# A change to a kernel

A Trainium2 kernel in raw Bass. Each change is traced through the code before it is run; then its result is given, and at the end why.

## The inputs

From the reference program:

~~~python
D_MODEL = 1024
BATCH = 1
SEQ = 256
DEPTH = 2
CHUNK = 64
Q_BLOCK = 128
MEM_LEN = 256
BRANCH_W = D_MODEL // 2
HEAD_DIM = 64
D_RNN = BRANCH_W
RNN_BLOCKS = 8
RNN_BLOCK_W = D_RNN // RNN_BLOCKS
CONV_W = 4
RG_C = 8.0
DSA_HEADS = BRANCH_W // HEAD_DIM
DSA_LATENT = 128
IDX_HEADS = 8
IDX_DIM = 64
TOPK_MAX = 256
FOX_HEADS = BRANCH_W // HEAD_DIM
MEM_HEADS = 4
MEM_HEAD_DIM = 128
NUM_BUCKETS = 32
MAX_DISTANCE = 128
D_FF = 2816
N_BRANCH = 3
EPS = 1e-6
NEG = -1e30
IN_SPLITS = (D_RNN, D_RNN,
             DSA_HEADS * HEAD_DIM, DSA_LATENT, IDX_HEADS * IDX_DIM, IDX_DIM, IDX_HEADS,
             FOX_HEADS * HEAD_DIM, FOX_HEADS * HEAD_DIM, FOX_HEADS * HEAD_DIM, FOX_HEADS,
             D_MODEL, D_MODEL, D_MODEL)
D_IN = sum(IN_SPLITS)
kernel_name = 'hybrid_chunk_causal_rglru_dsa_fox_block'
~~~

The reference program's inputs, by name, type and shape:

~~~text
x: float32 [1, 256, 1024]
mem: float32 [1, 256, 1024]
ffn1_norm: float32 [2, 1024]
ffn1_w_gu: float32 [2, 1024, 5632]
ffn1_w_down: float32 [2, 2816, 1024]
mix_norm: float32 [2, 1024]
w_in: float32 [2, 1024, 6864]
conv_w: float32 [2, 4, 512]
conv_b: float32 [2, 512]
rg_wa: float32 [2, 8, 64, 64]
rg_ba: float32 [2, 512]
rg_wx: float32 [2, 8, 64, 64]
rg_bx: float32 [2, 512]
rg_lambda: float32 [2, 512]
kv_norm: float32 [2, 128]
w_uk: float32 [2, 8, 64, 128]
w_uv: float32 [2, 8, 128, 64]
forget_bias: float32 [2, 8]
w_branch: float32 [2, 3, 512, 1024]
w_out: float32 [2, 1024, 1024]
xattn_norm: float32 [2, 1024]
mem_norm: float32 [2, 1024]
w_mq: float32 [2, 1024, 512]
w_mkv: float32 [2, 1024, 1024]
w_mo: float32 [2, 512, 1024]
ffn2_norm: float32 [2, 1024]
ffn2_w_gu: float32 [2, 1024, 5632]
ffn2_w_down: float32 [2, 2816, 1024]
t5_bias: float32 [32, 8]
final_norm: float32 [1024]
~~~

## The kernel

This version passes the check below. Parts that the changes do not touch are left out, as marked.

~~~python
from contextlib import ExitStack
import numpy as np
import concourse.bass as bass
from concourse import mybir
F32 = mybir.dt.float32
F32R = mybir.dt.float32r
ACT = mybir.ActivationFunctionType
ALU = mybir.AluOpType
AX_X = mybir.AxisListType.X
P = 128
SEQ = 256
D = 1024
KT = D // P
TT = SEQ // P
DEPTH = 2
D_FF = 2816
FT = D_FF // P
PAIRS = FT // 2
BW = 512
BT = BW // P
HD = 64
# ... lines 22 to 31 left out
UC = 2048
HALF = UC // 2
RING = 3
# ... lines 35 to 37 left out
T5_PAIR = 4
# ... lines 39 to 44 left out
SUMS_OF = (4, 4, 2, 4, 4, 4)
# ... lines 46 to 52 left out
IDX_SLOTS = 8
MEM_SLOTS = 4
def slot_of(k):
# ... lines 56 to 61 stand in the diff
        self.uses = [0, 0, 0, 0]
        self.job_of = {}
        self.sum_no = {}
        self.last_sums = []
        self.turn = 0
        for st, n in (("ffn1", 0), ("ffn2", 3)):
# ... lines 68 to 80 stand in the diff
        if bank is None:
            bank = self.turn = (self.turn + 1) % 4
        self.jobs[name] = len(self.jobs)
        self.bank[name], self.use[name] = bank, self.uses[bank]
        self.uses[bank] += 1
    def acc_job(self, name):
        self.jobs[name] = len(self.jobs)
    def unit(self, name):
        self.units[name] = len(self.units)
    def sum(self, name, last):
        if last:
            self.last_sums.append(name)
        else:
# ... lines 94 to 100 stand in the diff
            self.job((name, 0))
            self.job((name, 1))
            self.job_of[name] = (name, 1)
        else:
            self.job(name)
# ... lines 106 to 163 left out
PLAN = Plan()
UNITS = len(PLAN.units)
ROUNDS = UNITS // RING
JOBS = len(PLAN.jobs)
# ... lines 168 to 181 left out
def block_kernel(nc, t, out):
    ctx = ExitStack()
    with ctx:
        place = {}
        floor = 16512
        def at(name, shape, dtype=F32, over=None, skip=0):
            nbytes = 4 * int(np.prod(shape[1:]))
            if over is None:
                start = at.top
                at.top += (nbytes + 31) // 32 * 32
            else:
                start = place[over] + skip
            place[name] = start
            return nc.alloc_sbuf_tensor_at(name, shape, dtype, offset=start)
        at.top = floor
        raw = at("raw", [P, RING, UC])
# ... lines 198 to 206 stand in the diff
        fox_bias = at("fox_bias", [P, HEADS, SEQ], over="mem_x")
        mrg_lo = at("mrg_lo", [P, KT, SEQ], F32R, over="mem_x")
        xr = at("xr", [P, BT, SEQ + CONV_W])
# ... lines 210 to 218 left out
        o_hi0, o_lo0, o_hi1, o_lo1 = (at(name, [P, BT, SEQ], F32R) for name in ("o_hi0", "o_lo0", "o_hi1", "o_lo1"))
# ... lines 220 to 237 left out
        h_s = at("h_s", [P, 2, SEQ], over="lg")
        h_f = at("h_f", [P, 2, SEQ], over="lg", skip=2048)
        h_hi = at("h_hi", [P, 2, SEQ], F32R, over="pt")
# ... lines 241 to 246 stand in the diff
        f_l = at("f_l", [HEADS, SEQ], over="gate", skip=1024)
        f_cum = at("f_cum", [HEADS, SEQ], over="gate", skip=2048)
        ones8 = at("ones8", [HEADS, SEQ], over="gate", skip=3072)
        brow = at("brow", [HEADS, SEQ + P], over="gate")
        tab = at("tab", [HEADS, BUCKETS], over="gate", skip=2048)
# ... lines 252 to 280 left out
        work = ctx.enter_context(nc.psum_tensor("work", [P, 4, 512], F32))
        acc = ctx.enter_context(nc.psum_tensor("acc", [P, TT, D], F32))
        brow_dram = nc.dram_tensor("brow_dram", (HEADS, SEQ + P), F32)
        rows_dram = nc.dram_tensor("rows_dram", (HEADS, ROWS, SEQ + P), F32)
        cum_dram = nc.dram_tensor("cum_dram", (HEADS, SEQ), F32)
        def sem(name):
            return ctx.enter_context(nc.semaphore(name))
        landed = [sem(f"landed{c}") for c in range(RING)]
        up_landed = [sem(f"up_landed{c}") for c in range(2)]
        misc_landed = sem("misc_landed")
        hi_ready = sem("hi_ready")
        lo_ready = sem("lo_ready")
        sum_used = sem("sum_used")
        bank_free = [sem(f"bank_free{b}") for b in range(4)]
        job_done = sem("job_done")
        acc_done = sem("acc_done")
        x_ready = sem("x_ready")
        x_in = [sem(f"x_in{tt}") for tt in range(TT)]
        gains_landed = sem("gains_landed")
        consts_landed = sem("consts_landed")
        params_landed = sem("params_landed")
# ... lines 302 to 308 stand in the diff
        consts_ready = sem("consts_ready")
        vec_ready = sem("vec_ready")
# ... lines 311 to 346 left out
        def wait_done(eng, l, name):
            eng.wait_ge(job_done, l * JOBS + PLAN.jobs[name] + 1)
        def wait_free(eng, l, name):
            b = PLAN.bank[name]
            eng.wait_ge(bank_free[b], l * PLAN.uses[b] + PLAN.use[name] + 1)
# ... lines 352 to 357 stand in the diff
                need[PLAN.bank[name]] = max(need.get(PLAN.bank[name], 0), PLAN.use[name] + 2)
            if free is not None:
                need[PLAN.bank[free]] = max(need.get(PLAN.bank[free], 0), PLAN.use[free] + 1)
            for b in sorted(need):
                eng.wait_ge(bank_free[b], l * PLAN.uses[b] + need[b])
        def bank_of(name):
            return bank_free[PLAN.bank[name]]
# ... lines 365 to 382 stand in the diff
                left()
# ... lines 384 to 390 stand in the diff
            eng.tensor_tensor(halves(w_lo, slot, kind, part), halves(raw, slot, kind, part),
                              halves(w_hi, slot, kind, part).bitcast(F32), ALU.subtract).then_inc(lo_ready, 1)
        def wait_sum(eng, l, name, more=0):
            eng.wait_ge(sum_used, l * PLAN.sums + more + PLAN.sum_no[name])
        def wait_left(eng, l, name):
            if name in PLAN.last_sums:
                eng.wait_ge(acc_done, l * 16 + 4 * (PLAN.last_sums.index(name) + 1))
            elif name in PLAN.sum_no:
                wait_sum(eng, l, name, 1)
            else:
                wait_done(eng, l, PLAN.job_of[name])
# ... lines 402 to 417 stand in the diff
            def load(l, u, src, dst=None):
                slot, turn, u0 = u
                sp.wait_ge(lo_ready, l * (2 * UNITS) + u0 * 2 + 2)
                sp.dma_start(dst if dst is not None else raw[:, slot, :], src).then_inc(landed[slot], 16)
            def cols(l, w, first, n, k0=0, kn=KT):
                return w[bass.ds(l, 1)].rearrange("o (k p) n -> p (o k) n", p=P)[:, k0:k0 + kn, first:first + n]
            def dst(u, kn, n=None):
                return raw[:, u[0], :].rearrange("p (k n) -> p k n", k=kn)
# ... lines 426 to 442 stand in the diff
            def branch(l, name, b, half):
                u = unit(name)
                src = t["w_branch"][bass.ds(l, 1), b].rearrange("o (k p) n -> p (o k) n", p=P)
                load(l, u, src[:, :, half * 512:half * 512 + 512], dst(u, BT))
# ... lines 447 to 455 left out
            for tt in range(TT):
                sp.dma_start(x[:, tt, :], t["x"][0].rearrange("(a p) d -> p a d", p=P)[:, tt, :]).then_inc(x_in[tt], 16)
# ... lines 458 to 507 left out
        def _(g):
# ... lines 509 to 523 left out
            def power(l, n, tt, diagonal=True):
                step = (SUMS_OF + SUMS_OF[:1])[n] // TT
                g.wait_ge(ssq_ready, l * SSQ + (sum(SUMS_OF[:n]) + step * (tt + 1)))
# ... lines 527 to 534 left out
                if diagonal:
                    g.drain()
                    e = g.tensor_scalar(diag[:, tt, :], ident[:], rstd[:, tt:tt + 1], None, ALU.mult)
                e.then_inc(rstd_ready, 1)
# ... lines 539 to 545 stand in the diff
             .then_inc(rows_stored, 16)
            g.wait_ge(rows_stored, 16)
# ... lines 548 to 557 left out
        def _(a):
            def squares(l, st):
                for b in range(2 * TT):
                    a.wait_ge(x_ready, l * 16 + (4 * st + b + 1))
# ... lines 562 to 568 left out
            def norm_his(l, n):
                a.wait_ge(gain_ready, l + 1)
                for k in range(KT):
                    norm_hi(l, n, k, act_hi, ("nt", n, k // 2))
            def copy_out(l, name, dst, src=None, scale=1.0):
# ... lines 574 to 616 stand in the diff
                    if j >= 2:
                        wait_evac(a, l, ("b" + kind[1] + "0", j % 2))
                    elif kind != "ga":
                        wait_evac(a, l, ("ba1" if kind == "gc" else "bc1", j % 2))
                    wait_done(a, l, name)
                    a.activation(gate[:, j % 2, :, :], ps2(name), ACT.Tanh, scale=0.5).then_inc(bank_of(name), 1)
                elif kind in ("qb", "qc", "kc"):
                    dst = {"qb": qb, "qc": qc, "kc": kc}[kind]
                    copy_out(l, name, dst[:, 2 * j:2 * j + 2, :])
                elif kind == "vc":
                    copy_out(l, name, vc[:, :, 256 * j:256 * j + 256])
                elif kind == "mk":
# ... lines 629 to 640 stand in the diff
            a.dma_start(tab[:], t["t5_bias"].rearrange("b h -> h b"), allow_slow_non_contiguous=True).then_inc(consts_landed, 16)
            a.dma_start(fb[:], t["forget_bias"].rearrange("l h -> h l"), allow_slow_non_contiguous=True).then_inc(consts_landed, 16)
            with a.Fori(0, DEPTH) as l:
# ... lines 644 to 646 left out
                first_split(l, 1)
                first_split(l, 2)
# ... lines 649 to 655 stand in the diff
                for j in range(2):
                    wait_done(a, l, f"gr{j}")
                    a.activation(gr[:, 2 * j:2 * j + 2, :], ps2(f"gr{j}"), ACT.Gelu_apprx_tanh)\
                     .then_inc(bank_of(f"gr{j}"), 1)
# ... lines 660 to 662 left out
                a.activation(ki[HD:P, :], ps("ki")[0:HD, 0:SEQ], ACT.Copy).then_inc(bank_of("ki"), 1)
# ... lines 664 to 671 left out
                for i in range(IDX_SLOTS):
                    blk, h, base, m = slot_of(i)
# ... lines 674 to 723 left out
                for s in range(STREAM + 3):
# ... lines 725 to 729 left out
                    if 0 <= s - 2 < STREAM:
                        k = s - 2
                        blk, h, base, m = slot_of(k)
# ... lines 733 to 740 left out
                    if 8 <= s - 3 < STREAM:
                        k = s - 3
                        blk, h, base, m = slot_of(k)
# ... lines 744 to 759 left out
                                 ps(("ql", k))[:, 0:2 * P].rearrange("p (h t) -> p h t", h=2))
# ... lines 761 to 823 left out
        def _(v):
            def norm_lo(l, n, k, hi, lo, name, order):
                if k % 2 == 0:
                    v.wait_ge(act_hi_ready, l * 40 + (order * 8 + k + 2))
# ... lines 828 to 834 stand in the diff
            def residual(l, st, scale):
                for b in range(2 * TT):
                    cols = slice((b % 2) * 512, (b % 2) * 512 + 512)
                    v.wait_ge(acc_done, l * 16 + (4 * st + b + 1))
# ... lines 839 to 872 stand in the diff
                    for half in range(2):
                        g2 = gate[:, half, :, :]
                        m2 = merged[:, 4 * j + 2 * half:4 * j + 2 * half + 2, :]
                        wait_done(v, l, (name, half))
                        if kind == "ba":
                            wait_evac(v, l, f"ga{2 * j + half}")
                            v.scalar_tensor_tensor(out=m2, in0=g2, scalar=1.0, in1=ps2((name, half)), op0=ALU.add,
                                                   op1=ALU.mult).then_inc(bank_of((name, half)), 1)
                            continue
                        wait_evac(v, l, f"g{kind[1]}{2 * j + half}")
# ... lines 883 to 886 left out
                        e.then_inc(bank_of((name, half)), 1)
# ... lines 888 to 897 left out
            with v.Fori(0, DEPTH) as l:
# ... lines 899 to 903 left out
                for c in (1, 2):
                    for part in range(2):
                        split_lo(v, l, (c, 0, c), part)
# ... lines 907 to 913 stand in the diff
                v.tensor_copy(nat[:], ps("nat")[:, 0:TT * NAT].rearrange("p (a n) -> p a n", a=TT))\
                 .then_inc(bank_of("nat"), 1)
                splits(v, split_lo, l, "misc")
# ... lines 917 to 919 left out
                for tt in range(TT):
                    v.scalar_tensor_tensor(out=c_nat[:, tt, :], in0=nat[:, tt, HEADS:HEADS + LAT], scalar=rstd[:, tt:tt + 1],
                                           in1=kvg[:], op0=ALU.mult,
                                           op1=ALU.mult).then_inc(c_ready, 1)
# ... lines 924 to 926 left out
                v.tensor_copy(ch[:, 7, :], ps("chan")[:, 7 * BT:8 * BT]).then_inc(bank_of("chan"), 1)
                wait_evac(v, l, "xr0")
# ... lines 929 to 941 left out
                for i in range(IDX_SLOTS):
                    blk, h, base, m = slot_of(i)
# ... lines 944 to 1008 left out
                for s in range(STREAM + 3):
                    if s < STREAM:
                        blk, h, base, m = slot_of(s)
# ... lines 1012 to 1039 left out
                    if 8 <= s - 3 < STREAM:
                        k = s - 3
                        blk, h, base, m = slot_of(k)
                        v.wait_ge(o_part, l * 20 + k + 1)
                        dst = (slice(base, base + HD), slice(m, m + 2), slice(blk * P, blk * P + P))
# ... lines 1045 to 1054 left out
                    if 2 <= s < 10:
                        k = s - 2
                        blk, h, base, m = slot_of(k)
                        v.wait_ge(o_part, l * 20 + k + 1)
                        dst = (slice(base, base + HD), slice(m, m + 2), slice(blk * P, blk * P + P))
# ... lines 1060 to 1112 left out
                for s in range(MEM_SLOTS):
                    v.wait_ge(o_part, l * 20 + 16 + s + 1)
                    dst = (slice(0, P), slice(2 * (s // 2), 2 * (s // 2) + 2), slice((s % 2) * P, (s % 2) * P + P))
                    v.tensor_tensor(o_lo[0][dst], ps(("mpv", s))[:, 0:2 * P].rearrange("p (h t) -> p h t", h=2),
                                    o_hi[0][dst].bitcast(F32), ALU.subtract).then_inc(bank_of(("mpv", s)), 1)
# ... lines 1118 to 1125 left out
            for tt in range(TT):
                v.wait_ge(rstd_ready, DEPTH * 12 + tt + 1)
                v.scalar_tensor_tensor(out=final_out[:, tt, :], in0=x[:, tt, :], scalar=rstd[:, tt:tt + 1],
                                       in1=final_gain[:], op0=ALU.mult, op1=ALU.mult).then_inc(out_ready, 1)
        @block.tensor
        def _(pe):
            def ready(l, u, part=1):
                slot, turn, u0 = u
                pe.wait_ge(lo_ready, l * (2 * UNITS) + u0 * 2 + (part + 1 + 2 * RING))
            def rows_over_rms(l, name, k, tt, src):
                return pe.matmul(ps2(name)[:, k % 2, tt * P:tt * P + P], src[:, tt, k * P:(k + 1) * P], diag[:, tt, :],
# ... lines 1137 to 1147 stand in the diff
            def columns(l, u, name, col, width, out_ps, x_hi, x_lo, kn, wait_k=None, last=True):
                slot = u[0]
                for k in range(kn):
# ... lines 1151 to 1157 stand in the diff
                                       start=(k == 0 and n == 0), stop=(k == kn - 1 and n == 2))
                return mm
            def two_tiles(l, name, col=0, x_hi=act_hi, x_lo=act_lo, kn=KT, job=None, wait_k=None, needs=()):
                job = job or name
                u = unit(name)
                wait_jobs(pe, l, needs, job)
                for m in range(2):
                    mm = columns(l, u, job, col + m * P, P, ps2(job)[:, m, :], x_hi, x_lo, kn,
                                 wait_k if m == 0 else None)
                mm.then_inc(job_done, 1)
            def rows(l, u, out_ps, cols, x_hi, x_lo):
                slot = u[0]
# ... lines 1170 to 1181 left out
            def sum_unit(l, u, a_hi, a_lo, k0, first, last, kk_wait=None):
                slot = u[0]
                def group(kk, tt, nh):
                    for n, (xx, ww) in enumerate(((a_hi, w_hi), (a_hi, w_lo), (a_lo, w_hi))):
                        mm = pe.matmul(acc[:, tt, nh * 512:nh * 512 + 512], xx[:, k0 + kk, tt * P:tt * P + P],
                                       ww[:, slot, kk * D + nh * 512:kk * D + nh * 512 + 512],
                                       start=(first and kk == 0 and n == 0), stop=(last and kk == 1 and n == 2),
                                       skip_group_check=True)
                    return mm
                if last:
                    ready(l, u)
                    if kk_wait:
                        kk_wait(1)
                    for tt in range(TT):
                        for nh in range(2):
                            for kk in range(2):
                                mm = group(kk, tt, nh)
                            mm.then_inc(acc_done, 1)
                else:
                    for kk in range(2):
                        ready(l, u, kk)
                        if kk_wait:
                            kk_wait(kk)
                        for tt in range(TT):
                            for nh in range(2):
# ... lines 1207 to 1236 stand in the diff
                    o = {"a": 0, "b": 0, "c": 1}[kind[1]]
                    if kind == "ba":
# ... lines 1239 to 1249 left out
            for b in range(4):
                pe.sem_inc(bank_free[b], 1)
            pe.sem_inc(lo_ready, 2 * RING)
            for tt in range(TT):
                pe.wait_ge(x_in[tt], 16)
                pe.sem_inc(x_ready, 2)
            pe.wait_ge(consts_ready, 1)
            pe.wait_ge(gains_landed, 5 * 16)
            pe.transpose(work[:, 0, 0:80], gains_in[:], ident[0:80, 0:80]).then_inc(setup_pe, 1)
            pe.wait_ge(vec_ready, 1)
            with pe.Fori(0, DEPTH) as l:
                transposes(l, 0)
# ... lines 1262 to 1268 stand in the diff
                wait_free(pe, l, "nat")
                rows(l, u, lambda tt: ps("nat")[:, tt * NAT:tt * NAT + NAT], (HD, MISC), act_hi, act_lo)\
                    .then_inc(job_done, 1)
                wait_free(pe, l, "chan")
                pe.wait_ge(params_landed, l * 192 + 192)
                pe.matmul(ps("chan")[:, 0:8 * BT], chan_in[:], ident[0:8 * BT, 0:8 * BT], start=True, stop=True)\
                  .then_inc(job_done, 1)
                two_tiles(l, "qi0")
                two_tiles(l, "qi1")
                for i in range(IDX_SLOTS):
                    blk, h, base, m = slot_of(i)
# ... lines 1280 to 1284 left out
                    mm.then_inc(job_done, 1)
                    if i == 3:
# ... lines 1287 to 1290 left out
                        mm.then_inc(job_done, 1)
# ... lines 1292 to 1312 left out
                for s in range(STREAM + 3):
# ... lines 1314 to 1323 left out
                    if 0 <= s - 2 < STREAM:
                        k = s - 2
                        blk, h, base, m = slot_of(k)
# ... lines 1327 to 1337 left out
                    if 8 <= s - 3 < STREAM:
                        k = s - 3
                        blk, h, base, m = slot_of(k)
# ... lines 1341 to 1345 left out
                    if s < STREAM:
                        blk, h, base, m = slot_of(s)
# ... lines 1348 to 1356 left out
                        mm.then_inc(job_done, 1)
                    if 8 <= s + 1 < STREAM:
                        k = s + 1
                        blk, h, base, m = slot_of(k)
                        wait_jobs(pe, l, ["qb0", "qb1"], ("ql", k))
                        for j in range(2):
                            mm = pe.matmul(ps(("ql", k))[:, j * P:j * P + P], w_uk[base:base + HD, m + j, :],
                                           qb[base:base + HD, m + j, blk * P:blk * P + P], start=True, stop=True)
                        mm.then_inc(job_done, 1)
                    if 13 <= s < 17:
# ... lines 1367 to 1371 left out
                        mm.then_inc(job_done, 1)
# ... lines 1373 to 1375 left out
                for j in range(4):
                    sum_unit(l, unit(f"out{j}"), mrg_hi, mrg_lo, 2 * j, j == 0, j == 3,
# ... lines 1378 to 1384 stand in the diff
                    for j in range(2):
                        h = 2 * (s // 2) + j
                        mm = pe.matmul(mem_logits(s)[:, j, :], mem_q[:, h, (s % 2) * P:(s % 2) * P + P],
                                       mem_k[:, h, :], start=True, stop=True)
                    mm.then_inc(job_done, 1)
                for j in range(2):
                    v_unit(l, f"mv{j}", mem_hi, mem_lo)
                    for s in (2 * j, 2 * j + 1):
# ... lines 1393 to 1398 left out
                        mm.then_inc(job_done, 1)
# ... lines 1400 to 1407 left out
                for j in range(2):
                    sum_unit(l, unit(f"mo{j}"), o_hi[0], o_lo[0], 2 * j, j == 0, j == 1,
                             lambda kk, j=j: wait_jobs(pe, l, [("mpv", 2 * j), ("mpv", 2 * j + 1)]))
# ... lines 1411 to 1429 left out
~~~

## The check

Each version is built for the chip and then run in the instruction-level simulator with its race detector on. The run must end, and the outputs must be finite and agree with the reference within bounds. A version can fail by a data race, a semaphore race, a deadlock, NaN or inf, wrong values, a read of memory that it has not written, or a refusal by the build. The simulator fills memory that was never written with NaN and refuses most reads of bytes that still belong to an earlier tile.

## Change 1, to the kernel above

~~~diff
--- before.py
+++ after.py
@@ -56,6 +56,12 @@
     blk, pr = (k % 8) // 4, k % 4
     h = HEAD_PAIRS[pr][0]
     return blk, h, HD * (h % 2), h // 2
+FFN_ORDER = [("tile", 0)]
+for _i in range(PAIRS - 2):
+    FFN_ORDER += [("tile", 2 * _i + 1), ("tile", 2 * _i + 2), ("down", _i)]
+FFN_ORDER += [("tile", FT - 3), ("tile", FT - 2), ("tile", FT - 1), ("down", PAIRS - 2), ("down", PAIRS - 1)]
+FFN_LOOP = PAIRS - 4
+assert len(FFN_ORDER) == RING * PAIRS
 class Plan:
     def __init__(self):
         self.units, self.jobs, self.bank, self.use = {}, {}, {}, {}
@@ -68,13 +74,14 @@
             if st == "ffn2":
                 self.mix()
             self.norm(n)
-            for i in range(PAIRS):
-                for c in range(RING):
-                    self.units[(st, i, c)] = len(self.units)
-                self.job((st, 2 * i), 0)
-                self.job((st, 2 * i + 1), 1)
-                self.job_of[(st, i, 0)], self.job_of[(st, i, 1)] = (st, 2 * i), (st, 2 * i + 1)
-                self.sum((st, i, 2), i == PAIRS - 1)
+            for at, (kind, no) in enumerate(FFN_ORDER):
+                self.units[(st, at)] = len(self.units)
+                if kind == "tile":
+                    for g in range(2):
+                        self.job((st, no, g), 2 * (no % 2) + g)
+                    self.job_of[(st, at)] = (st, no, 1)
+                else:
+                    self.sum((st, at), at == len(FFN_ORDER) - 1)
         assert len(self.units) % RING == 0
         self.sums = len(self.sum_no)
     def job(self, name, bank=None):
@@ -94,7 +101,7 @@
             self.sum_no[name] = len(self.sum_no)
     def norm(self, n):
         for j in range(4):
-            self.job(("nt", n, j), j)
+            self.acc_job(("nt", n, j))
     def w_unit(self, name):
         self.unit(name)
         if name[0] == "b":
@@ -198,9 +205,9 @@
         w_hi = at("w_hi", [P, RING, UC], F32R)
         w_lo = at("w_lo", [P, RING, UC], F32R)
         x = at("x", [P, TT, D])
-        act_hi = at("act_hi", [P, KT, SEQ], F32R)
-        act_lo = at("act_lo", [P, KT, SEQ], F32R)
-        junk = at("junk", [P, 2 * TT, 512], over="act_hi")
+        act = at("act", [P, 2, KT, SEQ], F32R)
+        act_hi, act_lo = act[:, 0, :, :], act[:, 1, :, :]
+        junk = at("junk", [P, 2 * TT, 512], over="act")
         mem_x = at("mem_x", [P, TT, D])
         rg_i = at("rg_i", [P, BT, SEQ], over="mem_x")
         rg_a = at("rg_a", [P, BT, SEQ], over="mem_x", skip=4096)
@@ -241,6 +248,9 @@
         h_lo = at("h_lo", [P, 2, SEQ], F32R, over="pt", skip=2048)
         ql = at("ql", [P, 2, 2, P])
         ol = at("ol", [P, 2, 2, P])
+        gu_s = at("gu_s", [P, 2, 2, SEQ], over="ql")
+        last_hi = at("last_hi", [P, 2, SEQ], F32R, over="o_hi0")
+        last_lo = at("last_lo", [P, 2, SEQ], F32R, over="o_hi0", skip=2048)
         mem_pt = (pt, at("mem_pt", [P, 2, 2, 2, P], over="ql"))
         gate = at("gate", [P, 2, 2, SEQ])
         f_z = at("f_z", [HEADS, SEQ], over="gate")
@@ -302,7 +312,10 @@
         ssq_ready = sem("ssq_ready")
         rstd_ready = sem("rstd_ready")
         act_hi_ready = sem("act_hi_ready")
+        nt_evacuated = sem("nt_evacuated")
+        cross_ready = sem("cross_ready")
         silu_ready = sem("silu_ready")
+        h_f_ready = sem("h_f_ready")
         h_hi_ready = sem("h_hi_ready")
         h_lo_ready = sem("h_lo_ready")
         gain_ready = sem("gain_ready")
@@ -352,6 +365,8 @@
         def wait_evac(eng, l, name):
             b = PLAN.bank[name]
             eng.wait_ge(bank_free[b], l * PLAN.uses[b] + PLAN.use[name] + 2)
+        def wait_nt(eng, l, n, j):
+            eng.wait_ge(nt_evacuated, l * 16 + (4 * n + j + 1))
         def wait_jobs(eng, l, evacuated, free=None):
             need = {}
             for name in evacuated:
@@ -365,18 +380,21 @@
         def ps(name):
             return work[:, PLAN.bank[name], :]
         def ps2(name):
+            if name[0] == "nt":
+                return acc2(name[2])
             return work[:, PLAN.bank[name], :].rearrange("p (a b) -> p a b", a=2)
-        def mem_logits(s):
+        def acc2(s):
             return acc[:, s // 2, 512 * (s % 2):512 * (s % 2) + 512].rearrange("p (a b) -> p a b", a=2)
+        mem_logits = acc2
         def halves(tile, slot, u, part):
             if u == "misc":
                 return tile[:, slot, :].rearrange("p (k n) -> p k n", k=KT)[:, 4 * part:4 * part + 4, 0:MISC]
             return tile[:, slot, HALF * part:HALF * (part + 1)]
-        def split_hi(eng, l, u, part, left, misc=False, pair=None):
+        def split_hi(eng, l, u, part, left, misc=False, up=None):
             slot, turn, u0 = u
             if part == 0:
-                if pair is not None:
-                    eng.wait_ge(up_landed[slot], (l * (2 * PAIRS) + pair + 1) * 16)
+                if up is not None:
+                    eng.wait_ge(up_landed[up[0]], (l * (2 * PAIRS) + up[1] + 1) * 16)
                 eng.wait_ge(landed[slot], (l * ROUNDS + turn + 1) * 16)
                 if misc:
                     eng.wait_ge(misc_landed, l * 32 + 32)
@@ -384,7 +402,7 @@
             kind = "misc" if misc else None
             eng.activation(halves(w_hi, slot, kind, part), halves(raw, slot, kind, part), ACT.Copy)\
                .then_inc(hi_ready, 1)
-        def split_lo(eng, l, u, part, left=None, misc=False, pair=None):
+        def split_lo(eng, l, u, part, left=None, misc=False, up=None):
             slot, turn, u0 = u
             eng.wait_ge(hi_ready, l * (2 * UNITS) + u0 * 2 + part + 1)
             kind = "misc" if misc else None
@@ -402,16 +420,26 @@
         def unit(name):
             u = PLAN.units[name]
             return u % RING, u // RING, u
-        def ffn_unit(st, i, c):
-            base = PLAN.units[(st, 0, 0)]
-            return c, i + base // RING, i * RING + (base + c)
+        def ffn_unit(st, at, i=0):
+            base = PLAN.units[(st, 0)]
+            return at % RING, i + (base + at) // RING, i * RING + (base + at)
+        def up_of(st, at, i=0):
+            kind, no = FFN_ORDER[at]
+            return (no % 2, i + (no // 2 + PAIRS * (st == "ffn2"))) if kind == "tile" else None
+        def wait_tile(eng, l, st, no, i=0):
+            eng.wait_ge(job_done, l * JOBS + i * 4 + (PLAN.jobs[(st, no, 1)] + 1))
+        def wait_tile_bank(eng, l, st, no, g, more, i=0):
+            b = PLAN.bank[(st, no, g)]
+            eng.wait_ge(bank_free[b], l * PLAN.uses[b] + i + (PLAN.use[(st, no, g)] + more))
+        def tile_no(st, no):
+            return FT * (st == "ffn2") + no
         def splits(eng, split, l, name, parts=(0, 1)):
             u = PLAN.units[name] + RING
             misc = u == PLAN.units["misc"]
-            first = PLAN.units[("ffn2", 0, 0)]
-            pair = PAIRS if u in (first, first + 1) else None
+            first = PLAN.units[("ffn2", 0)]
+            up = up_of("ffn2", u - first) if first <= u < first + RING else None
             for part in parts:
-                split(eng, l, (u % RING, u // RING, u), part, lambda: wait_left(eng, l, name), misc, pair)
+                split(eng, l, (u % RING, u // RING, u), part, lambda: wait_left(eng, l, name), misc, up)
         block = ctx.enter_context(nc.Block())
         @block.sync
         def _(sp):
@@ -426,17 +454,23 @@
             def ffn(l, st, w_gu, w_down):
                 gu = w_gu[bass.ds(l, 1)].rearrange("o (k p) (g n) -> p (o k) g n", p=P, g=2)
                 dn = w_down[bass.ds(l, 1)].rearrange("o (f p) n -> p (o f) n", p=P)
-                def pair(i):
-                    for c in range(2):
-                        u = ffn_unit(st, i, c)
-                        d = raw[:, c, :].rearrange("p (k g n) -> p k g n", k=KT, g=2)
-                        load(l, u, gu[:, :, 0, bass.ds(i * (2 * P) + c * P, P)], d[:, :, 0, :])
-                        sp.dma_start(d[:, :, 1, :], gu[:, :, 1, bass.ds(i * (2 * P) + c * P, P)])\
-                          .then_inc(up_landed[c], 16)
-                    u = ffn_unit(st, i, 2)
-                    load(l, u, dn[:, bass.ds(i * 2, 2), :], dst(u, 2))
-                with sp.Fori(0, PAIRS) as i:
-                    pair(i)
+                def step(at, i=0):
+                    u = ffn_unit(st, at, i)
+                    kind, no = FFN_ORDER[at]
+                    if kind == "tile":
+                        d = raw[:, u[0], :].rearrange("p (k g n) -> p k g n", k=KT, g=2)
+                        load(l, u, gu[:, :, 0, bass.ds(i * (2 * P) + no * P, P)], d[:, :, 0, :])
+                        sp.dma_start(d[:, :, 1, :], gu[:, :, 1, bass.ds(i * (2 * P) + no * P, P)])\
+                          .then_inc(up_landed[no % 2], 16)
+                    else:
+                        load(l, u, dn[:, bass.ds(i * 2 + 2 * no, 2), :], dst(u, 2))
+                for at in range(4):
+                    step(at)
+                with sp.Fori(0, FFN_LOOP) as i:
+                    for at in range(4, 7):
+                        step(at, i)
+                for at in range(4 + RING * FFN_LOOP, RING * PAIRS):
+                    step(at)
             def w_in(l, name, col):
                 u = unit(name)
                 load(l, u, cols(l, t["w_in"], col, 256), dst(u, KT))
@@ -539,7 +573,7 @@
             for tt in range(TT):
                 power(0, 0, tt)
             g.wait_ge(brow_ready, 1)
-            g.wait_ge(job_done, PLAN.jobs[("ffn1", 2 * T5_PAIR)] + 1)
+            g.wait_ge(job_done, PLAN.jobs[("ffn1", 2 * T5_PAIR, 1)] + 1)
             g.dma_start(brow_dram[:, :], brow[:]).then_inc(brow_stored, 16)
             g.wait_ge(brow_stored, 16)
             g.dma_start(rows_dram[:, :, :], brow_dram[:, :].unsqueeze(1).to_broadcast([HEADS, ROWS, SEQ + P]))\
@@ -574,43 +608,61 @@
                 wait_done(a, l, name)
                 a.activation(dst, ps2(name) if src is None else src, ACT.Copy, scale=scale).then_inc(bank_of(name), 1)
             def ffn(l, st):
-                def hidden(i, c):
-                    f = PLAN.jobs[(st, 0)]
-                    a.wait_ge(job_done, l * JOBS + i * 2 + (f + c + 1))
-                    a.activation(h_s[:, c, :], work[:, c, 0:SEQ], ACT.Silu).then_inc(silu_ready, 1)
-                def hidden_hi(i, c):
-                    b = PLAN.use[(st, c)]
-                    a.wait_ge(bank_free[c], l * PLAN.uses[c] + i + (b + 2))
-                    if not (isinstance(i, int) and i == 0):
-                        wait_sum(a, l, (st, 0, 2), i)
-                    a.activation(h_hi[:, c, :], h_f[:, c, :], ACT.Copy).then_inc(h_hi_ready, 1)
-                def pair(i, last):
-                    def nxt(c, part):
-                        if not last:
-                            def left():
-                                if c < 2:
-                                    a.wait_ge(job_done, l * JOBS + i * 2 + (PLAN.jobs[(st, 0)] + c + 1))
-                                else:
-                                    wait_sum(a, l, (st, 0, 2), i + 1)
-                            split_hi(a, l, ffn_unit(st, i + 1, c), part, left,
-                                     pair=i + (1 + PAIRS * (st == "ffn2")) if c < 2 else None)
-                        elif st == "ffn1" and c < 2:
-                            split_hi(a, l, (c, PLAN.units["xr0"] // RING, PLAN.units["xr0"] + c), part,
-                                     lambda: wait_left(a, l, (st, i, c)))
-                    hidden(i, 0)
-                    nxt(0, 0)
-                    hidden_hi(i, 0)
-                    nxt(0, 1)
-                    hidden(i, 1)
-                    hidden_hi(i, 1)
-                    nxt(1, 0)
-                    nxt(1, 1)
-                    nxt(2, 0)
-                    nxt(2, 1)
-                pair(0, False)
-                with a.Fori(1, PAIRS - 1) as i:
-                    pair(i, False)
-                pair(PAIRS - 1, True)
+                def gated(no, i=0):
+                    c = no % 2
+                    wait_tile(a, l, st, no, i)
+                    for g in range(2):
+                        a.activation(gu_s[:, c, g, :], work[:, 2 * c + g, SEQ:2 * SEQ], ACT.Copy).then_inc(cross_ready, 1)
+                def silu(no, i=0):
+                    c = no % 2
+                    wait_tile_bank(a, l, st, no, 0, 2, i)
+                    a.activation(h_s[:, c, :], gu_s[:, c, 0, :], ACT.Silu).then_inc(silu_ready, 1)
+                def h_high(no, i=0, dst=h_hi):
+                    c = no % 2
+                    a.wait_ge(h_f_ready, l * (2 * FT) + i * 2 + (tile_no(st, no) + 1))
+                    a.activation(dst[:, c, :], h_f[:, c, :], ACT.Copy).then_inc(h_hi_ready, 1)
+                def nxt(at, part, i=0):
+                    kind, no = FFN_ORDER[at]
+                    def left():
+                        if kind == "tile":
+                            wait_tile(a, l, st, no, i)
+                        else:
+                            wait_sum(a, l, (st, at), i + 1)
+                    split_hi(a, l, ffn_unit(st, at + RING, i), part, left, up=up_of(st, at + RING, i))
+                def tile(at, i=0, high=True):
+                    no = FFN_ORDER[at][1]
+                    gated(no, i)
+                    nxt(at, 0, i)
+                    silu(no, i)
+                    nxt(at, 1, i)
+                    if high:
+                        h_high(no, i)
+                def triple(n, i=0):
+                    at = 1 + RING * n
+                    tile(at, i)
+                    tile(at + 1, i, False)
+                    wait_sum(a, l, (st, at + 2), i + 1)
+                    h_high(2 * n + 2, i)
+                    for part in range(2):
+                        nxt(at + 2, part, i)
+                tile(0)
+                triple(0)
+                with a.Fori(0, FFN_LOOP) as i:
+                    triple(1, i)
+                triple(PAIRS - 3)
+                at = RING * PAIRS - 5
+                tile(at)
+                gated(FT - 2)
+                nxt(at + 1, 0)
+                silu(FT - 2)
+                nxt(at + 1, 1)
+                h_high(FT - 2, dst=last_hi)
+                gated(FT - 1)
+                silu(FT - 1)
+                h_high(FT - 1, dst=last_hi)
+                if st == "ffn1":
+                    splits(a, split_hi, l, (st, at + 2))
+                    splits(a, split_hi, l, (st, at + 3))
             def filler(l, name):
                 kind, j = name[:2], int(name[2])
                 if kind[0] == "g" and kind != "gr":
@@ -629,12 +681,12 @@
                     copy_out(l, name, mem_k[:, 2 * j:2 * j + 2, :])
             def first_split(l, c):
                 def left():
-                    if c < 2:
-                        a.wait_ge(bank_free[c], l * PLAN.uses[c] + 1)
+                    if c == 0:
+                        a.wait_ge(bank_free[3], l * PLAN.uses[3] + 1)
                     else:
                         a.wait_ge(x_ready, l * 16 + 4)
                 for part in range(2):
-                    split_hi(a, l, (c, 0, c), part, left, pair=0 if c < 2 else None)
+                    split_hi(a, l, (c, 0, c), part, left, up=up_of("ffn1", c))
             for n, name in enumerate(("ffn1_norm", "mix_norm", "xattn_norm", "ffn2_norm", "mem_norm")):
                 a.dma_start(gains_in[16 * n:16 * n + 16, :], t[name].rearrange("l (k p) -> (l k) p", p=P))\
                  .then_inc(gains_landed, 16)
@@ -649,7 +701,7 @@
                 ffn(l, "ffn1")
                 squares(l, 1)
                 norm_his(l, 1)
-                splits(a, split_hi, l, ("ffn1", PAIRS - 1, 2))
+                splits(a, split_hi, l, ("ffn1", RING * PAIRS - 1))
                 for j in range(2):
                     copy_out(l, f"xr{j}", xr[:, 2 * j:2 * j + 2, CONV_W - 1:CONV_W - 1 + SEQ])
                     splits(a, split_hi, l, f"xr{j}")
@@ -828,7 +880,7 @@
                 e = v.scalar_tensor_tensor(out=lo[:, k, :], in0=ps2(name)[:, k % 2, :], scalar=gain[:, n, k:k + 1],
                                            in1=hi[:, k, :].bitcast(F32), op0=ALU.mult, op1=ALU.subtract)
                 if k % 2:
-                    e.then_inc(bank_of(name), 1)
+                    e.then_inc(nt_evacuated if name[0] == "nt" else bank_of(name), 1)
             def norm_los(l, n, order):
                 for k in range(KT):
                     norm_lo(l, n, k, act_hi, act_lo, ("nt", n, k // 2), order)
@@ -839,34 +891,57 @@
                     v.scalar_tensor_tensor(out=x[:, b // 2, cols], in0=acc[:, b // 2, cols], scalar=scale,
                                            in1=x[:, b // 2, cols], op0=ALU.mult, op1=ALU.add).then_inc(x_ready, 1)
             def ffn(l, st):
-                def hidden(i, c):
-                    v.wait_ge(silu_ready, l * (2 * FT) + i * 2 + (FT * (st == "ffn2") + c + 1))
-                    v.tensor_tensor(h_f[:, c, :], h_s[:, c, :], work[:, c, SEQ:2 * SEQ], ALU.mult)\
-                     .then_inc(bank_free[c], 1)
-                def hidden_lo(i, c):
-                    v.wait_ge(h_hi_ready, l * (2 * FT) + i * 2 + (FT * (st == "ffn2") + c + 1))
-                    v.tensor_tensor(h_lo[:, c, :], h_f[:, c, :], h_hi[:, c, :].bitcast(F32), ALU.subtract)\
+                def added(no, i=0):
+                    c = no % 2
+                    for g in range(2):
+                        v.wait_ge(cross_ready, l * (4 * FT) + i * 4 + (2 * tile_no(st, no) + g + 1))
+                        v.tensor_tensor(gu_s[:, c, g, :], gu_s[:, c, g, :], work[:, 2 * c + g, 0:SEQ], ALU.add)\
+                         .then_inc(bank_free[2 * c + g], 1)
+                def product(no, i=0):
+                    c = no % 2
+                    v.wait_ge(silu_ready, l * (2 * FT) + i * 2 + (tile_no(st, no) + 1))
+                    v.drain()
+                    v.tensor_tensor(h_f[:, c, :], h_s[:, c, :], gu_s[:, c, 1, :], ALU.mult).then_inc(h_f_ready, 1)
+                def h_low(no, i=0, hi=h_hi, lo=h_lo):
+                    c = no % 2
+                    v.wait_ge(h_hi_ready, l * (2 * FT) + i * 2 + (tile_no(st, no) + 1))
+                    v.tensor_tensor(lo[:, c, :], h_f[:, c, :], hi[:, c, :].bitcast(F32), ALU.subtract)\
                      .then_inc(h_lo_ready, 1)
-                def pair(i, last):
-                    def nxt(c, part):
-                        if not last:
-                            split_lo(v, l, ffn_unit(st, i + 1, c), part)
-                        elif st == "ffn1" and c < 2:
-                            split_lo(v, l, (c, PLAN.units["xr0"] // RING, PLAN.units["xr0"] + c), part)
-                    hidden(i, 0)
-                    nxt(0, 0)
-                    hidden_lo(i, 0)
-                    nxt(0, 1)
-                    hidden(i, 1)
-                    hidden_lo(i, 1)
-                    nxt(1, 0)
-                    nxt(1, 1)
-                    nxt(2, 0)
-                    nxt(2, 1)
-                pair(0, False)
-                with v.Fori(1, PAIRS - 1) as i:
-                    pair(i, False)
-                pair(PAIRS - 1, True)
+                def nxt(at, part, i=0):
+                    split_lo(v, l, ffn_unit(st, at + RING, i), part)
+                def tile(at, i=0, low=True):
+                    no = FFN_ORDER[at][1]
+                    added(no, i)
+                    nxt(at, 0, i)
+                    product(no, i)
+                    nxt(at, 1, i)
+                    if low:
+                        h_low(no, i)
+                def triple(n, i=0):
+                    at = 1 + RING * n
+                    tile(at, i)
+                    tile(at + 1, i, False)
+                    h_low(2 * n + 2, i)
+                    for part in range(2):
+                        nxt(at + 2, part, i)
+                tile(0)
+                triple(0)
+                with v.Fori(0, FFN_LOOP) as i:
+                    triple(1, i)
+                triple(PAIRS - 3)
+                at = RING * PAIRS - 5
+                tile(at)
+                added(FT - 2)
+                nxt(at + 1, 0)
+                product(FT - 2)
+                nxt(at + 1, 1)
+                h_low(FT - 2, hi=last_hi, lo=last_lo)
+                added(FT - 1)
+                product(FT - 1)
+                h_low(FT - 1, hi=last_hi, lo=last_lo)
+                if st == "ffn1":
+                    splits(v, split_lo, l, (st, at + 2))
+                    splits(v, split_lo, l, (st, at + 3))
             def filler(l, name):
                 kind, j = name[:2], int(name[2])
                 if kind[0] == "b":
@@ -907,7 +982,7 @@
                 ffn(l, "ffn1")
                 residual(l, 0, 0.5)
                 norm_los(l, 1, 1)
-                splits(v, split_lo, l, ("ffn1", PAIRS - 1, 2))
+                splits(v, split_lo, l, ("ffn1", RING * PAIRS - 1))
                 for name in ("xr0", "xr1", "gr0", "gr1"):
                     splits(v, split_lo, l, name)
                 wait_done(v, l, "nat")
@@ -1137,11 +1212,11 @@
                                  start=True, stop=True)
             def transposes(l, n):
                 place = (0, 1, 4, 5)[n]
-                for j in range(4):
-                    wait_free(pe, l, ("nt", n, j))
                 for tt in range(TT):
                     pe.wait_ge(rstd_ready, l * 12 + (2 * place + tt + 1))
                     for k in range(KT):
+                        if tt == 0 and k == KT // 2:
+                            pe.wait_ge(x_ready, l * 16 + (4 * n + 4))
                         mm = rows_over_rms(l, ("nt", n, k // 2), k, tt, x)
                         if tt == TT - 1 and k % 2:
                             mm.then_inc(job_done, 1)
@@ -1151,7 +1226,7 @@
                     if k % (kn // 2) == 0:
                         ready(l, u, k // (kn // 2))
                     if wait_k is not None and k % 2 == 0:
-                        wait_evac(pe, l, (wait_k[0], wait_k[1], k // 2))
+                        wait_nt(pe, l, wait_k, k // 2)
                     first = k * (UC // kn) + col
                     for n, (xx, ww) in enumerate(((x_hi, w_hi), (x_hi, w_lo), (x_lo, w_hi))):
                         mm = pe.matmul(out_ps, ww[:, slot, first:first + width], xx[:, k, :],
@@ -1207,30 +1282,45 @@
                                 mm = group(kk, tt, nh)
                     mm.then_inc(sum_used, 1)
             def ffn(l, st, n):
-                def pair(i, first, last):
-                    for c in range(2):
-                        u = ffn_unit(st, i, c)
-                        b = PLAN.use[(st, c)]
-                        pe.wait_ge(bank_free[c], l * PLAN.uses[c] + i + (b + 1))
-                        for k in range(KT):
-                            if k % 4 == 0:
-                                ready(l, u, k // 4)
-                            if first and c == 0 and k % 2 == 0:
-                                wait_evac(pe, l, ("nt", n, k // 2))
-                            for g in range(2):
-                                at_w = k * 256 + g * P
-                                for q, (xx, ww) in enumerate(((act_hi, w_hi), (act_hi, w_lo), (act_lo, w_hi))):
-                                    mm = pe.matmul(work[:, c, g * SEQ:g * SEQ + SEQ], ww[:, c, at_w:at_w + P],
-                                                   xx[:, k, :], start=(k == 0 and q == 0 and g == 0),
-                                                   stop=(k == KT - 1 and q == 2), skip_group_check=True)
-                        mm.then_inc(job_done, 1)
-                    def hidden(kk):
-                        pe.wait_ge(h_lo_ready, l * (2 * FT) + i * 2 + (FT * (st == "ffn2") + kk + 1))
-                    sum_unit(l, ffn_unit(st, i, 2), h_hi, h_lo, 0, first, last, hidden)
-                pair(0, True, False)
-                with pe.Fori(1, PAIRS - 1) as i:
-                    pair(i, False, False)
-                pair(PAIRS - 1, False, True)
+                def gate_up(at, i=0):
+                    u = ffn_unit(st, at, i)
+                    no, slot = FFN_ORDER[at][1], u[0]
+                    c = no % 2
+                    for g in range(2):
+                        wait_tile_bank(pe, l, st, no, g, 1, i)
+                    for k in range(KT):
+                        if k % 4 == 0:
+                            ready(l, u, k // 4)
+                        if at == 0 and k % 2 == 0:
+                            wait_nt(pe, l, n, k // 2)
+                        for g in range(2):
+                            at_w = k * 256 + g * P
+                            pe.matmul(work[:, 2 * c + g, :], w_hi[:, slot, at_w:at_w + P], act[:, :, k, :],
+                                      start=(k == 0), stop=False, skip_group_check=True)
+                            mm = pe.matmul(work[:, 2 * c + g, 0:SEQ], w_lo[:, slot, at_w:at_w + P], act_hi[:, k, :],
+                                           start=False, stop=(k == KT - 1), skip_group_check=True)
+                            if k == KT - 1:
+                                mm.then_inc(job_done, 1)
+                def down(at, i=0, hi=h_hi, lo=h_lo):
+                    no = FFN_ORDER[at][1]
+                    def operand(kk):
+                        pe.wait_ge(h_lo_ready, l * (2 * FT) + i * 2 + (tile_no(st, 2 * no) + kk + 1))
+                    sum_unit(l, ffn_unit(st, at, i), hi, lo, 0, at == 3, at == RING * PAIRS - 1, operand)
+                for at in range(3):
+                    gate_up(at)
+                down(3)
+                with pe.Fori(0, FFN_LOOP) as i:
+                    gate_up(4, i)
+                    gate_up(5, i)
+                    down(6, i)
+                at = 4 + RING * FFN_LOOP
+                gate_up(at)
+                gate_up(at + 1)
+                down(at + 2)
+                for e in range(3):
+                    gate_up(at + 3 + e)
+                down(at + 6)
+                down(at + 7, hi=last_hi, lo=last_lo)
             def filler(l, name):
                 kind, j = name[:2], int(name[2])
                 if kind[0] == "b":
@@ -1262,7 +1352,7 @@
                 ffn(l, "ffn1", 0)
                 transposes(l, 1)
                 for n, name in enumerate(("xr0", "xr1", "gr0", "gr1")):
-                    two_tiles(l, name, wait_k=("nt", 1) if n == 0 else None)
+                    two_tiles(l, name, wait_k=1 if n == 0 else None)
                 u = unit("misc")
                 wait_free(pe, l, "ki")
                 columns(l, u, "ki", 0, P, ps("ki")[:, 0:SEQ], act_hi, act_lo, KT).then_inc(job_done, 1)
@@ -1378,7 +1468,7 @@
                              lambda kk, j=j: pe.wait_ge(mrg_ready, l * 4 + j + 1))
                 filler(l, "mk1")
                 transposes(l, 2)
-                two_tiles(l, "mq0", wait_k=("nt", 2))
+                two_tiles(l, "mq0", wait_k=2)
                 two_tiles(l, "mq1")
                 for s in range(MEM_SLOTS):
                     wait_jobs(pe, l, [f"mk{s // 2}", f"mq{s // 2}"])
~~~

### Trace

1. Hunks in the diff's order.
- `FFN_ORDER`, `FFN_LOOP`: a new order of 33 FFN units.
- `Plan`: units `(st, at)`; two jobs per tile, on banks `2*(no%2)+g`; `norm` makes acc jobs.
- `act`: act_hi and act_lo joined; `junk` over it.
- `gu_s` over ql, `last_hi`/`last_lo` over o_hi0.
- New semaphores `nt_evacuated`, `cross_ready`, `h_f_ready`; `wait_nt`, `acc2`.
- `split_hi`/`split_lo`: `up=` replaces `pair=`, indexing `up_landed`.
- `ffn_unit`, `up_of`, `wait_tile`, `wait_tile_bank`, `splits`: index helpers.
- sync `ffn`: loads by `step`, with `.then_inc(up_landed[no % 2], 16)`.
- gpsimd: a job name. scalar: new `ffn`, `first_split`, a splits name.
- vector: norm_lo's increment, new `ffn`, a splits name.
- tensor: `transposes` into acc, `wait_nt`, new `ffn` with 512-wide matmuls, `wait_k` as an integer.

2. The order, with PAIRS = 11 and FT = 22. Position 0 is tile 0. For _i = 0..8 the positions 1+3i, 2+3i, 3+3i are tile 2i+1, tile 2i+2, down i. Positions 28, 29, 30 are tiles 19, 20, 21; 31 and 32 are downs 9 and 10. That is 33 = RING * 11, so the assert holds. The loop runs 7 trips over 4..6, reaching position 24; the tail starts at 25 (tile 17). Tiles at 4+3i are 3+2i, so `bass.ds(i * (2 * P) + no * P, P)` matches. Coverage is complete.

3. Are the bank and job counts right? Each trip has an odd tile (banks 2, 3) and an even tile (banks 0, 1), so each bank advances by one, matching `+ i` in `wait_tile_bank`. Four job increments per trip match `i * 4`; each g has its own `mm.then_inc(job_done, 1)` at k = 7, and the plan registers two jobs per tile. The tail uses plain names. These counts agree.

4. Is the wide matmul legal and its sum right? `act[:, :, k, :]` is [128, 2, 256], 512 columns, one bank. At k = 0 `start=True` opens that bank alone, since each (c, g) has its own. Columns 0:256 collect hi·hi plus w_lo·hi; columns 256:512 collect w_hi·act_lo. `gated` copies the second half and `added` adds the first: one PSUM input, one SBUF input. ACT copies bank 2c+1 while DVE reads bank 2c, which are different banks; both follow `wait_tile`. The arithmetic is complete.

5. Buffer reuse. gu_s[c] is rewritten by `gated(no+2)` after ACT passed `h_high(no)`, which waits on `h_f_ready` from the product, its last reader. h_hi[1] is rewritten for tile 2n+1 after `wait_sum(a, l, (st, at + 2), i + 1)` of the previous triple, so down n-1 has read it; h_lo follows through h_hi_ready. Tiles 20 and 21 go to last_hi because down 9 still uses h_hi. last_hi and last_lo take 2048 bytes each inside o_hi0's 4096; gu_s takes 4096, which ql plus ol supply. No overwrite is found.

6. Does the order deadlock? ACT `tile(0)` splits unit 3 and triple(0) splits 4 and 5, then waits for down 0. Down 0 needs unit 3 and h_lo of tiles 0 and 1, which DVE makes before tile 2's `added`. At the end, triple(8) splits unit 30, `tile(28)` splits 31, and `nxt(at + 1, ...)` splits 32; none waits for a later down. It progresses.

7. The transposes into acc. `rstd_ready` for tt = 0 covers the first rows' x, hence acc banks 0 and 1 of the residual; at k = 4 PE waits `x_ready` for l*16+4n+4, which covers all four banks (n = 0: 4, the preset 2+2). down(3) writes acc only after gate_up(0) passed `wait_nt` for k//2 = 0..3. These are ordered.

8. The load semaphores. The old code kept `up_landed[c]` with c also the slot. Now it is selected by `no % 2` while the slot is `at % RING`. Are two DMAs on one of them ever in flight together? Position 0 is tile 0, slot 0, `up_landed[0]`; position 2 is tile 2, slot 2, also `up_landed[0]`. Their loads wait only on `lo_ready` at u0*2+2: 2 and 6. PE's `pe.sem_inc(lo_ready, 2 * RING)` gives 6 before anything is split. So sync issues both up halves with no wait for tile 0's landing.

9. Who waits? Unit 0's split waits `(l*22 + 0 + 1)*16 = 16` on `up_landed[0]`. Tile 0's DMA and tile 2's DMA each add 16 there, so either one, or parts of both, can meet it. The Trainium skill's DMA page says that completion is not FIFO per issuing engine, and that a semaphore shared by two DMAs in flight can pass its count before the first has landed. `landed[0]` does not help: it belongs to the gate half, a separate DMA, and says nothing of the up half in raw[:, 0].

10. Does it recur? In steady state tile 2n at 3n-1 and tile 2n+2 at 3n+2 share a slot, so the second load waits for the first's split: ordered. Odd tiles 1 (position 1) and 3 (position 4) are likewise ordered. At the tail tile 19 (position 28, slot 1) and tile 21 (position 30, slot 0) share `up_landed[1]`; position 30's load waits for unit 27's split only, and unit 28's split comes later. The same overlap therefore appears there, and again in ffn2 and the second layer, where unit first+2's load waits for the split of first-1, not of first.

11. Is there a fault met sooner? The remaining renamed waits (`wait_nt` 16 per layer, `cross_ready` 4*FT, `h_f_ready` 2*FT) count consistently. `first_split` for c = 0 waits `bank_free[3]`, whose last use is tile 21, the last reader of slot 0; c = 1 waits x_ready. Lines 644 to 646 and 458 to 507 are left out; nothing printed there bears on the finding.

12. Weighing. The reordering, banks and buffers hold. The fault is the shared `up_landed[0]` for tiles 0 and 2, present at the very first loads on every schedule, since nothing orders tile 2's increment after the wait for 16. A premature split of raw (a data race) is its possible consequence, but the ambiguous wait comes first. The forecast is that the race detector will report a semaphore race.

Verdict before the run: it fails with a semaphore race (chance of passing: 9 in 100).

### Result

The version failed with a semaphore race.

~~~text
SemaphoreRace: Activation (I-9316) waits for semaphore $103 up_landed0 >= 16, which can be met by SP (I-160) (incremented it to 16) and also by SP (I-186) (incremented it to 32): on hardware the wait may pass after either.
~~~

## Trying a fix

Steps 8 to 10 found this. Activation I-9316 is unit 0's split, waiting for up_landed0 >= 16; SP I-160 is tile 0's up load, SP I-186 tile 2's. One semaphore and one count per slot also cures tiles 19 and 21, since each slot's load waits for its previous split.

~~~diff
--- before.py
+++ after.py
@@ -297,5 +297,5 @@
             return ctx.enter_context(nc.semaphore(name))
         landed = [sem(f"landed{c}") for c in range(RING)]
-        up_landed = [sem(f"up_landed{c}") for c in range(2)]
+        up_landed = [sem(f"up_landed{c}") for c in range(RING)]
         misc_landed = sem("misc_landed")
         hi_ready = sem("hi_ready")
@@ -395,5 +395,5 @@
             if part == 0:
                 if up is not None:
-                    eng.wait_ge(up_landed[up[0]], (l * (2 * PAIRS) + up[1] + 1) * 16)
+                    eng.wait_ge(up_landed[up[0]], (l * up[1] + up[2] + 1) * 16)
                 eng.wait_ge(landed[slot], (l * ROUNDS + turn + 1) * 16)
                 if misc:
@@ -425,6 +425,8 @@
             return at % RING, i + (base + at) // RING, i * RING + (base + at)
         def up_of(st, at, i=0):
-            kind, no = FFN_ORDER[at]
-            return (no % 2, i + (no // 2 + PAIRS * (st == "ffn2"))) if kind == "tile" else None
+            if FFN_ORDER[at][0] != "tile":
+                return None
+            tiles = [p for p in range(at % RING, len(FFN_ORDER), RING) if FFN_ORDER[p][0] == "tile"]
+            return at % RING, 2 * len(tiles), i + (tiles.index(at) + len(tiles) * (st == "ffn2"))
         def wait_tile(eng, l, st, no, i=0):
             eng.wait_ge(job_done, l * JOBS + i * 4 + (PLAN.jobs[(st, no, 1)] + 1))
@@ -462,5 +464,5 @@
                         load(l, u, gu[:, :, 0, bass.ds(i * (2 * P) + no * P, P)], d[:, :, 0, :])
                         sp.dma_start(d[:, :, 1, :], gu[:, :, 1, bass.ds(i * (2 * P) + no * P, P)])\
-                          .then_inc(up_landed[no % 2], 16)
+                          .then_inc(up_landed[u[0]], 16)
                     else:
                         load(l, u, dn[:, bass.ds(i * 2 + 2 * no, 2), :], dst(u, 2))
~~~

Slot 0 carries tiles 0 and 21, slots 1 and 2 ten tiles each, so a layer adds 4, 20 and 20 loads, which the waits now count. A slot's next up load follows lo_ready of its earlier split, hence after the wait on that semaphore. The new risks are one more semaphore and a miscount; the rewritten buffers and the reuse of acc may still hide a second fault behind the first. Chance of passing: 76 in 100.

The patched version passed the check.

The run confirms that one semaphore and one count per slot remove the ambiguous wait; it was not run on a chip. The patch cures the fault: no wait or order is added, the new tile order, its loops and overlaps all stay, and the price is a third `up_landed` semaphore. No second fault appeared. Tiles 19 and 21 are mended by the same lines, though no run tested that place alone.

## Why change 1 failed

The rule, which the Trainium skill's DMA page supports: a wait must be met by one known set of increments, and two DMAs in flight on one semaphore can fill a count together. In the original kernel `up_landed[c]` belonged to slot c, whose next load waited for its previous split.

A chip is exposed too: the page reports stale reads when two DMAs in flight share a semaphore, so unit 0 may be split before its up half has landed (not run here).

The trace in hindsight. The forecast before the first run was right. Steps 8 and 9 decided it: two load thresholds that the preset already meets, then one wait that two increments can fill. Both steps hold.

Step 10's second overlap recounts correctly: tiles 19 and 21, positions 28 and 30, slots 1 and 0, on `up_landed[1]`. The message does not name it. The patched version does not have it, since the semaphores there go by slot.

The patched version's pass in the simulator also supports the order, banks and overlays that steps 2 to 7 closed, as the patch leaves those unchanged. Step 11 set lines 644 to 646 and 458 to 507 aside; nothing was rested on them.

To carry over. When a change reorders loads over ring slots, check that each DMA semaphore is still indexed by the slot whose reuse wait orders its increments; otherwise look for loads sharing it whose increments are ordered neither after the first one's wait nor after the increments that this wait counts. Sharing alone is no fault: in the failed version tiles 1 and 3 shared `up_landed[1]` safely.
